# A change to a kernel

A Trainium2 kernel in raw Bass for eight cores. Each change is traced through the code before it is run; then its result is given, and at the end why.

## The reference

~~~python
import jax, jax.numpy as jnp
from jax import lax
import numpy as np
D_MODEL = 1024
BATCH = 8
SEQ = 8192
DEPTH = 1
DEC_BATCH = 16
DEC_SEQ = 32
PAST_LEN = 2048
CHUNK = 64
SGU_CHUNK = 128
N_SGU_HEADS = 4
SGU_WIDTH = D_MODEL // 2
SGU_HEAD_DIM = SGU_WIDTH // N_SGU_HEADS
N_CONV_GROUPS = 4
CONV_WIDTH = D_MODEL // 2
CONV_K = 3
MIX_WIDTH = SGU_WIDTH + CONV_WIDTH
IN_PROJ = 2 * SGU_WIDTH + 3 * CONV_WIDTH
N_MEM = 256
N_MEM_HEADS = 4
MEM_HEAD_DIM = D_MODEL // N_MEM_HEADS
D_FF = -(-8 * D_MODEL // (3 * 256)) * 256
ALPHA = (2.0 * DEPTH) ** 0.25
BETA = (8.0 * DEPTH) ** -0.25
LN_EPS = 1e-5
kernel_name = 'hybrid_sgu_shortconv_memxattn_step'
def _layernorm(x, g, b):
    xf = x.astype(jnp.float32)
    mu = jnp.mean(xf, axis=-1, keepdims=True)
    xc = xf - mu
    var = jnp.mean(jnp.square(xc), axis=-1, keepdims=True)
    return (xc * lax.rsqrt(var + LN_EPS) * g + b).astype(x.dtype)
def _chunk_mask(n):
    idx = jnp.arange(n) // CHUNK
    return idx[None, :] <= idx[:, None]
def _sgu_prompt(u, v, w_s, b_s):
    bsz, s = v.shape[0], v.shape[1]
    n = s // SGU_CHUNK
    w = jnp.where(_chunk_mask(SGU_CHUNK)[None], w_s, 0.0).astype(v.dtype)
    vc = v.reshape(bsz, n, SGU_CHUNK, N_SGU_HEADS, SGU_HEAD_DIM)
    mixed = jnp.einsum('hij,bnjhc->bnihc', w, vc) + b_s.T[None, None, :, :, None]
    return u * mixed.reshape(u.shape)
def _sgu_sample(u, v, w_s, b_s):
    t = v.shape[1]
    w = jnp.where(_chunk_mask(t)[None], w_s[:, :t, :t], 0.0).astype(v.dtype)
    mixed = jnp.einsum('hij,bjhc->bihc', w, v) + b_s[:, :t].T[None, :, :, None]
    return u * mixed
def _layer(x, conv_prev, mem_k, mem_v, sgu_fn,
           w_in, sgu_ln_g, sgu_ln_b, w_s, b_s, w_conv, w_out, ln_mix_g, ln_mix_b,
           w_q, w_mem_o, ln_mem_g, ln_mem_b,
           w_gate, w_up, w_down, ln_ffn_g, ln_ffn_b):
    bsz, s, _ = x.shape
    z = x @ w_in
    u, v, gb, gc, xin = jnp.split(
        z, np.cumsum([SGU_WIDTH, SGU_WIDTH, CONV_WIDTH, CONV_WIDTH]).tolist(), axis=-1)
    u = u.reshape(bsz, s, N_SGU_HEADS, SGU_HEAD_DIM)
    v = _layernorm(v.reshape(bsz, s, N_SGU_HEADS, SGU_HEAD_DIM), sgu_ln_g, sgu_ln_b)
    a_out = sgu_fn(u, v, w_s, b_s).reshape(bsz, s, SGU_WIDTH)
    cx = gc * xin
    cat = jnp.concatenate([conv_prev, cx], axis=1)
    conv = (cat[:, 0:s] * w_conv[0] + cat[:, 1:s + 1] * w_conv[1]
            + cat[:, 2:s + 2] * w_conv[2])
    conv_state = cat[:, -(CONV_K - 1):]
    b_out = gb * conv
    mix = jnp.concatenate([a_out, b_out], axis=-1) @ w_out
    x = _layernorm(ALPHA * x + mix, ln_mix_g, ln_mix_b)
    q = (x @ w_q).reshape(bsz, s, N_MEM_HEADS, MEM_HEAD_DIM)
    sc = jnp.einsum('bshd,bmhd->bhsm', q, mem_k).astype(jnp.float32) * (MEM_HEAD_DIM ** -0.5)
    p = jax.nn.softmax(sc, axis=-1).astype(x.dtype)
    o = jnp.einsum('bhsm,bmhd->bshd', p, mem_v).reshape(bsz, s, D_MODEL)
    x = _layernorm(ALPHA * x + o @ w_mem_o, ln_mem_g, ln_mem_b)
    f = (jax.nn.silu(x @ w_gate) * (x @ w_up)) @ w_down
    x = _layernorm(ALPHA * x + f, ln_ffn_g, ln_ffn_b)
    return x, conv_state, v
def setup_inputs(seed: int = 0) -> dict:
    key = jax.random.key(seed)
    ks = iter(jax.random.split(key, 40))
    nrm = lambda shape, scale: jax.random.normal(next(ks), shape, jnp.float32) * scale
    gain = lambda shape: 1.0 + nrm(shape, 0.01)
    L = DEPTH
    return {
        'x_prompt': nrm((BATCH, SEQ, D_MODEL), 1.0),
        'x_sample': nrm((DEC_BATCH, DEC_SEQ, D_MODEL), 1.0),
        'cache_mem_k': nrm((L, DEC_BATCH, N_MEM, N_MEM_HEADS, MEM_HEAD_DIM), 1.0),
        'cache_mem_v': nrm((L, DEC_BATCH, N_MEM, N_MEM_HEADS, MEM_HEAD_DIM), BETA),
        'state_conv': nrm((L, DEC_BATCH, CONV_K - 1, CONV_WIDTH), 1.0),
        'mem_prompt': nrm((BATCH, N_MEM, D_MODEL), 1.0),
        'w_in': nrm((L, D_MODEL, IN_PROJ), D_MODEL ** -0.5),
        'sgu_ln_g': gain((L, N_SGU_HEADS, SGU_HEAD_DIM)),
        'sgu_ln_b': nrm((L, N_SGU_HEADS, SGU_HEAD_DIM), 0.01),
        'w_s': nrm((L, N_SGU_HEADS, SGU_CHUNK, SGU_CHUNK), SGU_CHUNK ** -0.5),
        'b_s': gain((L, N_SGU_HEADS, SGU_CHUNK)),
        'w_conv': nrm((L, CONV_K, CONV_WIDTH), CONV_K ** -0.5),
        'w_out': nrm((L, MIX_WIDTH, D_MODEL), BETA * MIX_WIDTH ** -0.5),
        'ln_mix_g': gain((L, D_MODEL)),
        'ln_mix_b': nrm((L, D_MODEL), 0.01),
        'w_q': nrm((L, D_MODEL, D_MODEL), D_MODEL ** -0.5),
        'w_mem_k': nrm((L, D_MODEL, D_MODEL), D_MODEL ** -0.5),
        'w_mem_v': nrm((L, D_MODEL, D_MODEL), BETA * D_MODEL ** -0.5),
        'w_mem_o': nrm((L, D_MODEL, D_MODEL), BETA * D_MODEL ** -0.5),
        'ln_mem_g': gain((L, D_MODEL)),
        'ln_mem_b': nrm((L, D_MODEL), 0.01),
        'w_gate': nrm((L, D_MODEL, D_FF), D_MODEL ** -0.5),
        'w_up': nrm((L, D_MODEL, D_FF), D_MODEL ** -0.5),
        'w_down': nrm((L, D_FF, D_MODEL), BETA * D_FF ** -0.5),
        'ln_ffn_g': gain((L, D_MODEL)),
        'ln_ffn_b': nrm((L, D_MODEL), 0.01),
    }
def reference(x_prompt, x_sample, cache_mem_k, cache_mem_v, state_conv, mem_prompt,
              w_in, sgu_ln_g, sgu_ln_b, w_s, b_s, w_conv, w_out, ln_mix_g, ln_mix_b,
              w_q, w_mem_k, w_mem_v, w_mem_o, ln_mem_g, ln_mem_b,
              w_gate, w_up, w_down, ln_ffn_g, ln_ffn_b):
    hp, hs = x_prompt, x_sample
    bp = x_prompt.shape[0]
    mk_p, mv_p, cv_p, cv_s, sv_s = [], [], [], [], []
    for l in range(DEPTH):
        shared = (w_in[l], sgu_ln_g[l], sgu_ln_b[l], w_s[l], b_s[l], w_conv[l], w_out[l],
                  ln_mix_g[l], ln_mix_b[l], w_q[l], w_mem_o[l], ln_mem_g[l], ln_mem_b[l],
                  w_gate[l], w_up[l], w_down[l], ln_ffn_g[l], ln_ffn_b[l])
        mk = (mem_prompt @ w_mem_k[l]).reshape(bp, N_MEM, N_MEM_HEADS, MEM_HEAD_DIM)
        mv = (mem_prompt @ w_mem_v[l]).reshape(bp, N_MEM, N_MEM_HEADS, MEM_HEAD_DIM)
        pad = jnp.zeros((bp, CONV_K - 1, CONV_WIDTH), hp.dtype)
        hp, cp, _ = _layer(hp, pad, mk, mv, _sgu_prompt, *shared)
        hs, cs, vs = _layer(hs, state_conv[l], cache_mem_k[l], cache_mem_v[l], _sgu_sample, *shared)
        mk_p.append(mk); mv_p.append(mv); cv_p.append(cp); cv_s.append(cs); sv_s.append(vs)
    mem_k_prompt = jnp.stack(mk_p)
    mem_v_prompt = jnp.stack(mv_p)
    conv_prompt = jnp.stack(cv_p)
    conv_sample = jnp.stack(cv_s)
    sgu_v_sample = jnp.stack(sv_s)
    return (hp, hs, mem_k_prompt, mem_v_prompt, conv_prompt, conv_sample, sgu_v_sample)
~~~

## The kernel

This version passes the check below. Parts that the changes do not touch are left out, as marked.

~~~python
import contextlib
import numpy as np
import concourse.bass as bass
import concourse.mybir as mybir
from concourse.bass_utils import run_bass_kernel_spmd
F32 = mybir.dt.float32
BF16 = mybir.dt.bfloat16
AF = mybir.ActivationFunctionType
ALU = mybir.AluOpType
D = 1024
DFF = 2816
ALPHA = 2.0 ** 0.25
EPS = 1e-5
NCORES = 8
# ... lines 15 to 32 left out
        self.dma = dma
        self.stream = stream
        self.cnt = 0
class Sched:
# ... lines 37 to 40 left out
    def op(self, eng, fn, reads=(), writes=(), dma=None, extra_deps=()):
# ... lines 42 to 72 left out
    def emit(self, final_wait_eng="sync"):
# ... lines 74 to 98 left out
        with contextlib.ExitStack() as st:
            sems = {e: st.enter_context(nc.semaphore("s_" + e)) for e in COMPUTE}
            dsems = {s: st.enter_context(nc.semaphore("d_" + s)) for s in self.stream_cnt}
            block = st.enter_context(nc.Block())
            for e in QUEUES:
# ... lines 104 to 106 left out
                def body(eng, ops=ops, e=e):
                    waited = {}
                    dwaited = {}
                    for o in ops:
                        best, dmadeps = o.deps
                        for pe_, d in best.items():
                            if waited.get(pe_, 0) < d.sig:
                                eng.wait_ge(sems[pe_], d.sig)
                                waited[pe_] = d.sig
                        for s, c in dmadeps.items():
                            if dwaited.get(s, 0) < c:
# ... lines 118 to 120 left out
                        if o.dma:
# ... lines 122 to 124 left out
                    if e == final_wait_eng:
                        for s, c in self.stream_cnt.items():
                            if dwaited.get(s, 0) < c:
                                eng.wait_ge(dsems[s], c)
# ... lines 129 to 144 stand in the diff
        tab["gu%d" % j] = 4096
    for h in range(2):
        for p, nk in enumerate((8, 8, 6)):
            tab["d%d%d" % (h, p)] = nk * 512
    return tab
SMP = ("q0", "q1", "sk", "sv", "mo0", "mo1")
def sample_tile(NT):
    return min(6, NT - 2)
# ... lines 153 to 164 stand in the diff
        if t < NT - 1:
            sa += ["in_v"]
        sb += ["gu%d" % j for j in range(11)]
        if t < NT - 1:
            sb += DN
        if t + 1 == ST:
            sb += ["mo0", "mo1"]
    return sa + DN[:4], sb + DN[4:]
def build(NT, debug=False):
    nc = bass.Bass("TRN2", target_bir_lowering=False)
    SEQ = NT * 512
# ... lines 176 to 208 left out
    ST = sample_tile(NT)
    with contextlib.ExitStack() as st:
        def T(name, shape, dt):
            return st.enter_context(nc.sbuf_tensor(name, shape, dt))
        rings = [[T("ringA%d" % i, [128, 4096], BF16) for i in range(NA)], [T("ringB%d" % i, [128, 4096], BF16) for i in range(NB)]]
        xbuf = [T("xbuf%d" % i, [128, 4, D], F32) for i in range(2)]
        F = [T("feat%d" % i, [128, 8, 512], BF16) for i in range(2)]
        F1 = T("F1", [128, 8, 512], BF16)
        hT = T("hT", [128, NKF, 512], BF16)
# ... lines 218 to 220 left out
        lng = [T("lng%d" % i, [128, D], F32) for i in range(3)]
# ... lines 222 to 226 left out
        wT = T("wT", [128, 4, 128], BF16)
# ... lines 228 to 252 left out
        S = Sched(nc)
        op = S.op
        B = {}
        def buf(name, excl=False):
            if name not in B:
                B[name] = Buf(name, excl)
            return B[name]
        b_bank = [buf("bank%d" % i, True) for i in range(8)]
        b_rings = [[buf("ringA%d" % i) for i in range(NA)], [buf("ringB%d" % i) for i in range(NB)]]
        b_hT = [buf("hT%d" % i) for i in range(NKF)]
        b_hTs = [buf("hTs%d" % i) for i in range(NKF)]
        b_F1 = [[buf("F1_%d_%d" % (c, s)) for s in range(4)] for c in range(8)]
        b_F1s = [buf("F1s_%d" % c) for c in range(8)]
        clock = [0]
        zone = [range(8)]
        pairs = [(0, 2, 4, 6)]
# ... lines 269 to 292 left out
            turn["row"] += 1
            return row[i], buf("row%d" % i)
        def mm(out, lhsT, rhs, start, stop, reads, writes):
# ... lines 296 to 301 stand in the diff
            s.x, s.bx = xbuf[t % 2][:, j, :], buf("xb%d_%d" % (t % 2, j))
            cols = slice(j * 128, (j + 1) * 128)
# ... lines 304 to 309 stand in the diff
            s.yst = "yst%d_%d" % (t % 2, j)
            s.sample = False
            return s
        def sample_sub():
            s = Sub()
            s.j, s.SP = 4, 64
            s.x, s.bx = xs_sb[:, :], buf("xs_sb")
# ... lines 317 to 322 stand in the diff
            s.yst = "ysts"
            s.sample = True
            return s
        op("gpsimd", lambda e: e.memset(ident[:], 0.0), writes=[buf("ident")])
        op("gpsimd", lambda e: e.affine_select(out=ident[:], in_=ident[:], compare_op=ALU.not_equal, fill=1.0,
                                                base=0, pattern=[[-1, 128]], channel_multiplier=1),
# ... lines 329 to 336 stand in the diff
        op("scalar", lambda e: e.dma_start(out=wst[:, 0:512], in_=wsT), writes=[b_wst], dma="c_ws")
        op("scalar", lambda e: e.dma_start(out=ws2[32:64, 0:512], in_=wsT[0:32, :]), writes=[b_ws2], dma="c_w2")
        op("scalar", lambda e: e.dma_start(out=cs_sb[:].rearrange("p a b -> p (a b)"), in_=cst), writes=[buf("cs_sb")], dma="c_cs")
        op("scalar", lambda e: e.dma_start(out=bsb[:].rearrange("p a b -> p (a b)"), in_=b_s[0:1, :].to_broadcast([128, 512])),
           writes=[buf("bsb")], dma="c_bs")
        def load_ln(i):
            op("scalar", lambda e: e.dma_start(out=lng[i][:], in_=ln_g[i][0:1, :].to_broadcast([128, D])),
               writes=[buf("lng%d" % i)], dma="c_lg%d" % i)
            op("scalar", lambda e: e.dma_start(out=lnb[i][:], in_=ln_b[i][0:1, :].to_broadcast([128, D])),
               writes=[buf("lnb%d" % i)], dma="c_lb%d" % i)
        def load_sample():
            op("scalar", lambda e: e.dma_start(out=xs_sb[:], in_=xs), writes=[buf("xs_sb")], dma="c_xs")
            op("gpsimd", lambda e: e.dma_start(out=FXs[:].rearrange("p a b -> p (a b)"), in_=xsT), writes=[buf("FXs")], dma="xsT")
        wst3 = wst[:, 0:512].rearrange("p (h i) -> p h i", h=4)
        op("vector", lambda e: e.tensor_copy(out=wT[:], in_=wst3), reads=[b_wst], writes=[buf("wT")])
# ... lines 352 to 358 left out
        def gating_bias():
# ... lines 360 to 363 left out
            for h in range(4):
                op("vector", lambda e, h=h: e.scalar_tensor_tensor(out=bss[:, h, :], in0=bk2[:, h * 32:(h + 1) * 32], scalar=cs_sb[:, h, 8:9],
                                                                   in1=bsb[:, h, 0:32], op0=ALU.mult, op1=ALU.add),
                   reads=[bb2, buf("cs_sb"), buf("bsb")], writes=[buf("bss")])
            for h in range(4):
                op("vector", lambda e, h=h: e.scalar_tensor_tensor(out=bsb[:, h, :], in0=bk[:, h * 128:(h + 1) * 128], scalar=cs_sb[:, h, 8:9],
                                                                   in1=bsb[:, h, :], op0=ALU.mult, op1=ALU.add),
# ... lines 371 to 375 left out
        def cast_ahead(n):
            if n in frow:
                r = frow[n]
                op("gpsimd", lambda e: e.dma_start(out=fsc[r], in_=skd if n == "sk" else svd), writes=[buf("fsc%d" % r)], dma="y_" + n)
            else:
# ... lines 381 to 386 stand in the diff
            while loaded[q] <= min(upto, len(seqs[q]) - 1):
                i = loaded[q]
                loaded[q] += 1
# ... lines 390 to 395 stand in the diff
                       reads=[buf("fsc%d" % r)], writes=[bt], dma="r" + sn)
                    continue
                r, nv = prow[n], tab[n]
                uses = sum(x.count(n) for x in seqs)
                times[n] = times.get(n, 0) + 1
                first = min(TURN.get(n, 1), uses)
                if times[n] <= first and n not in early:
                    op("gpsimd", lambda e, tile=tile, r=r, nv=nv: e.dma_start(out=tile[:, 0:nv], in_=wpk[r, :, 0:nv]),
                       writes=[bt], dma="p" + sn)
                    if times[n] == first and uses > first and n[:2] != "mo":
                        back[q, i] = lambda tile=tile, r=r, nv=nv, bt=bt, sn=sn: op(
                            "sync", lambda e: e.dma_start(out=wsc[r, :, 0:nv], in_=tile[:, 0:nv]),
                            reads=[bt], writes=[buf("wsc%d" % r)], dma="w" + sn)
                    continue
                op("sync", lambda e, tile=tile, r=r, nv=nv: e.dma_start(out=tile[:, 0:nv], in_=wsc[r, :, 0:nv]),
                   reads=[buf("wsc%d" % r)], writes=[bt], dma="r" + sn)
        def use_piece(name, q=0, ahead=None):
            i = used[q]
            assert seqs[q][i] == name, (i, seqs[q][i], name)
            used[q] += 1
            if (q, i) in back:
                back.pop((q, i))()
# ... lines 418 to 427 stand in the diff
               writes=[buf("F%d_%d" % (i, j)) for j in range(4)], dma="xT%d" % i)
        def resid_half(s, bk, bb, half, li):
            sl = slice(half * 512, (half + 1) * 512)
            SP, j = s.SP, s.j
            bS = buf("st2_%d_%d" % (li, j))
            op("vector", lambda e: e.scalar_tensor_tensor(out=s.x[0:SP, sl], in0=s.x[0:SP, sl], scalar=ALPHA, in1=bk[0:SP, :],
                                                          op0=ALU.mult, op1=ALU.add), reads=[bb, s.bx], writes=[s.bx])
            op("vector", lambda e: e.bn_stats(out=st2[0:SP, li, j, half * 6:(half + 1) * 6], in_=s.x[0:SP, sl]),
               reads=[s.bx], writes=[bS])
        def ln_rstd(s, li):
            SP, j = s.SP, s.j
            bS, bM, bV, bR = [buf("%s_%d_%d" % (n, li, j)) for n in ("st2", "mv2", "ve2", "rs2")]
# ... lines 440 to 450 left out
        def ln_shift(s, li):
            SP, j = s.SP, s.j
            bR = buf("rs2_%d_%d" % (li, j))
# ... lines 454 to 472 left out
        def x_to_feat(s):
            to_feat(s.row, s.brow, s.SP, s.F0, [s.bF0])
        def proj_resid(s, pcs, src, b_src, li):
            SP = s.SP
            for half in range(2):
                rg, brg = pcs[half]
                brg = brg if isinstance(brg, list) else [brg]
                bk, bb = take()
                order = (0, 4, 1, 5, 2, 6, 7, 3) if li == 0 else range(8)
                for n, kc in enumerate(order):
                    mm(bk[0:SP, :], src[:, kc, :], rg[:, kc * 512:(kc + 1) * 512], n == 0, n == 7, [b_src[kc]] + brg, [bb])
                resid_half(s, bk, bb, half, li)
                give(bb)
            ln_full(s, li)
        def in_v(s, pc):
            rg, brg = pc
            SP, j = s.SP, s.j
            bk, bb = take()
            for kc in range(8):
                mm(bk[0:SP, :], s.FX[:, kc, :], rg[:, kc * 512:(kc + 1) * 512], kc == 0, kc == 7, [s.bFX, brg], [bb])
            s.vbank = bk, bb
        def v_stats(s):
            SP, j = s.SP, s.j
            bk, bb = s.vbank
            bS, bM, bV, bR, bN = [buf("%s_%d" % (n, j)) for n in ("st6", "mv4", "ve4", "rs4", "nm4")]
            for h in range(4):
                op("vector", lambda e, h=h: e.bn_stats(out=st6[0:SP, j, h, :], in_=bk[0:SP, h * 128:(h + 1) * 128]), reads=[bb], writes=[bS])
            for h in range(4):
                op("vector", lambda e, h=h: e.bn_aggr(out=mv4[0:SP, j, h, :], in_=st6[0:SP, j, h, :]), reads=[bS], writes=[bM])
            op("vector", lambda e: e.tensor_scalar(out=ve4[0:SP, j, :], in0=mv4[0:SP, j, :, 1], scalar1=EPS, scalar2=None, op0=ALU.add),
               reads=[bM], writes=[bV])
            op("gpsimd", lambda e: e.tensor_tensor(out=rs4[0:SP, j, :], in0=ve4[0:SP, j, :], in1=mhalf[0:SP, :], op=ALU.pow),
               reads=[bV, buf("mhalf")], writes=[bR])
        def v_norm(s):
            SP, j = s.SP, s.j
            bk, bb = s.vbank
            bM, bR, bN = [buf("%s_%d" % (n, j)) for n in ("mv4", "rs4", "nm4")]
            if not s.sample:
# ... lines 511 to 519 stand in the diff
            op("sync", lambda e: e.dma_start(out=g_[0:64, 0:512], in_=sgu_g[0:1, :].to_broadcast([64, 512])), writes=[bg], dma="c_g")
            op("sync", lambda e: e.dma_start(out=b_[0:64, 0:512], in_=sgu_b[0:1, :].to_broadcast([64, 512])), writes=[bb_], dma="c_b")
            for h in range(4):
                hs = slice(h * 128, (h + 1) * 128)
                op("vector", lambda e, h=h, hs=hs: e.tensor_scalar(out=n_[0:64, hs], in0=bk[0:64, hs], scalar1=mv4[0:64, j, h, 0:1],
                                                                   scalar2=rs4[0:64, j, h:h + 1], op0=ALU.subtract, op1=ALU.mult),
                   reads=[bb, bM, bR], writes=[bn])
            give(bb)
            op("scalar", lambda e: e.activation(out=v_ln_s[:], in_=n_[0:64, 0:512], func=AF.Copy), reads=[bn], writes=[buf("v_lns")])
            op("vector", lambda e: e.tensor_tensor(out=g_[0:64, 0:512], in0=n_[0:64, 0:512], in1=g_[0:64, 0:512], op=ALU.mult),
               reads=[bn, bg], writes=[bg])
            op("vector", lambda e: e.tensor_tensor(out=b_[0:64, 0:512], in0=g_[0:64, 0:512], in1=b_[0:64, 0:512], op=ALU.add),
               reads=[bg, bb_], writes=[bb_])
            op("sync", lambda e: e.dma_start(out=sv_o, in_=b_[0:64, 0:512]), reads=[bb_], dma="o_sv")
# ... lines 534 to 543 stand in the diff
            sg, bsg = take_scr()
            cx, bcx = take_scr()
            acc, bac = take_scr()
            us, bus = take_scr()
            op("vector", lambda e: e.scalar_tensor_tensor(out=sg[:, 0:512].rearrange("p (s i) -> p s i", s=4), in0=b0.rearrange("p (s i) -> p s i", s=4),
                                                          scalar=cs_sb[:, m, 7:8], in1=bsb[:, m:m + 1, :].to_broadcast([128, 4, 128]),
                                                          op0=ALU.mult, op1=ALU.add),
               reads=[bb0, buf("bsb"), buf("cs_sb")], writes=[bsg])
            for g in range(4):
                bk, bb = take()
                bks.append((bk, bb))
                for kc in range(8):
                    w = rg[:, kc * 512 + g * 128:kc * 512 + (g + 1) * 128]
                    mm(bk[:, :], w, FX[:, kc, :], kc == 0, kc == 7, bFX + [brg], [bb])
                    if smp:
                        mm(bs_[:, g * 64:(g + 1) * 64], w, FXs[:, kc, :], kc == 0, kc == 7, [buf("FXs"), brg], [bbs])
                if g == 0:
                    op("scalar", lambda e, bk=bk: e.activation(out=cx[:, 2:514], in_=bk, func=AF.Copy), reads=[bb], writes=[bcx])
            (bgc, bbgc), (bgb, bbgb), (bu, bbu) = bks[1:]
            op("scalar", lambda e: e.activation(out=us[:, 0:512], in_=bu, func=AF.Copy), reads=[bbu], writes=[bus])
            op("vector", lambda e: e.tensor_copy(out=cx[:, 0:2], in_=halo_p[:, m, :]), reads=[buf("halo_p")], writes=[bcx])
            op("vector", lambda e: e.tensor_tensor(out=cx[:, 2:514], in0=bgc, in1=cx[:, 2:514], op=ALU.mult),
               reads=[bbgc, bcx], writes=[bcx])
            op("vector", lambda e: e.tensor_scalar(out=acc[:, 0:512], in0=cx[:, 0:512], scalar1=cs_sb[:, m, 4:5], scalar2=None, op0=ALU.mult),
               reads=[bcx, buf("cs_sb")], writes=[bac])
            for q in (1, 2):
                op("vector", lambda e, q=q: e.scalar_tensor_tensor(out=acc[:, 0:512], in0=cx[:, q:q + 512], scalar=cs_sb[:, m, 4 + q:5 + q],
# ... lines 571 to 580 stand in the diff
            (s1, b1), (s2, b2), (s3, b3), (s4, b4) = [take_scr() for q in range(4)]
            xi_, us_, ac_, sg_ = s2[:, 0:64], s4[:, 0:64], s3[:, 0:64], s1[:, 0:64]
            op("scalar", lambda e: e.activation(out=xi_, in_=bs_[:, 0:64], func=AF.Copy), reads=[bbs], writes=[b2])
            op("scalar", lambda e: e.activation(out=us_, in_=bs_[:, 192:256], func=AF.Copy), reads=[bbs], writes=[b4])
# ... lines 585 to 588 left out
            op("vector", lambda e: e.tensor_tensor(out=cxs[:, :, 2:34], in0=v3(bs_[:, 64:128]), in1=v3(xi_), op=ALU.mult),
               reads=[bbs, b2], writes=[bcs])
            op("vector", lambda e: e.tensor_scalar(out=v3(ac_), in0=cxs[:, :, 0:32], scalar1=cs_sb[:, m, 4:5], scalar2=None, op0=ALU.mult),
# ... lines 592 to 608 left out
        def softmax_rows(s, pair, bb2, r0, r1):
            j = s.j
            bN, bD, bR = buf("nmx%d" % j), buf("den%d" % j), buf("rdn%d" % j)
# ... lines 612 to 623 left out
        def scores(s, pcs):
            pair, got = take(True)
            for (bk, bbk), (rg, brg) in zip(got, pcs):
                brg = brg if isinstance(brg, list) else [brg]
                for kc in range(8):
                    mm(bk[:, :], s.F0[:, kc, :], rg[:, kc * 512:(kc + 1) * 512], kc == 0, kc == 7, [s.bF0] + brg, [bbk])
            s.row, s.brow = take_row()
            bb2 = [b for a, b in got]
            softmax_rows(s, pair, bb2, 0, 128)
            give(*bb2)
        def p_to_feat(s):
            to_feat(s.row, s.brow, s.SP, s.F1, s.bF1)
        def sample_q(s):
            for n in range(2):
                rg, brg = use_piece("q%d" % n)
# ... lines 639 to 646 left out
        def sample_softmax(s):
            rg, brg = use_piece("sk", 0, 1)
# ... lines 649 to 660 left out
        def sample_o(s):
            rg, brg = use_piece("sv")
# ... lines 663 to 676 left out
        def gate_up(t, f, pc, smp):
            rg, brg = pc
# ... lines 679 to 693 left out
            sg, bsg = take_scr()
# ... lines 695 to 697 left out
            if smp:
                s1, b1 = take_scr()
# ... lines 700 to 721 left out
        def down_half(subs, half):
            was, zone[0] = zone[0], range(4)
            bks = [take() for s in subs[:4]]
            zone[0] = (7,)
            bks += [take() for s in subs[4:]]
            zone[0] = was
            def lazy():
                for p in range(3):
                    yield use_piece("d%d%d" % (half, p), 1)
            gen = down_mms(subs, bks, lazy())
            def d(n):
                for _ in range(n):
                    if next(gen) == NKF:
                        for s, (bk, bb) in zip(subs, bks):
                            down_resid(s, bk, bb, half)
                        if half == 0:
                            for s in subs:
                                down_stats(s, 0)
            return d
        def ln3_steps(s):
# ... lines 742 to 745 left out
            def c():
                ln_shift(s, 2)
                op("sync", lambda e: e.dma_start(out=s.y, in_=s.x[0:SP]), reads=[s.bx], dma=s.yst)
            return [a, lambda: ln_scale(s, 2), c]
        def skew(lists):
            out = []
            n = max([len(x) + i for i, x in enumerate(lists)] or [0])
            for k in range(n):
                for i, x in enumerate(lists):
                    if 0 <= k - i < len(x):
                        out.append(x[k - i])
            return out
        KT = hT[:, 0:4, :].rearrange("p a b -> p (a b)").rearrange("p (c m) -> p c m", c=8)
# ... lines 759 to 767 stand in the diff
                    m = q * 2 + i
                    for kc in range(8):
                        mm(bk[:, i * 256:(i + 1) * 256], rg[:, kc * 512 + m * 128:kc * 512 + (m + 1) * 128], memb[:, kc, :],
                           kc == 0, kc == 7, b_mem + [brg], [bb])
                c = n * 4 + q * 2
                sg, bsg = take_scr()
                op("scalar", lambda e, bk=bk, sg=sg: e.activation(out=sg[:, 0:512], in_=bk, func=AF.Copy), reads=[bb], writes=[bsg])
                op("vector", lambda e, bk=bk, c=c: e.tensor_copy(out=KT[:, c:c + 2, :], in_=bk.rearrange("p (c m) -> p c m", c=2)),
                   reads=[bb], writes=bKT)
                give(bb)
                op("sync", lambda e, sg=sg, c=c: e.dma_start(
# ... lines 779 to 785 stand in the diff
                for hh in range(2):
                    for dc in range(2):
                        o = (hh * 2 + dc) * 1024 + dm * 128
                        mm(bk[:, hh * 256:(hh + 1) * 256], rg[:, o:o + 128], KT[:, n * 4 + hh * 2 + dc, :], dc == 0, dc == 1,
                           bKT + [brg], [bb])
                op("scalar", lambda e, bk=bk, dm=dm: e.activation(out=dst[:, dm * 512:(dm + 1) * 512], in_=bk, func=AF.Copy, scale=1.0 / 16.0),
# ... lines 792 to 799 stand in the diff
                bk, bb = take()
                for dc in range(2):
                    kc = h * 2 + dc
                    mm(bk[:, :], KT[:, kc, mc * 128:(mc + 1) * 128], rg[:, kc * 512:(kc + 1) * 512], dc == 0, dc == 1,
                       bKT + [brg], [bb])
                op("scalar" if i % 2 else "vector",
                   (lambda e, bk=bk, i=i: e.activation(out=dst[:, i * 512:(i + 1) * 512], in_=bk, func=AF.Copy)) if i % 2 else
                   (lambda e, bk=bk, i=i: e.tensor_copy(out=dst[:, i * 512:(i + 1) * 512], in_=bk)),
# ... lines 808 to 869 stand in the diff
            if 1 < t < NT:
                steps += [lambda j=j: load_x(t, j) for j in range(4)]
            nf = [0]
# ... lines 873 to 876 left out
            def f(n=1, quiet=False):
                for _ in range(n):
                    if nf[0] == NKF:
                        return
                    if nf[0] % 2 == 0:
                        pcf[0] = use_piece("gu%d" % (nf[0] // 2), 1)
                    gate_up(t - 1, nf[0], pcf[0], smp_f)
                    nf[0] += 1
                    if not quiet:
                        step()
            if t == NT:
                x_to_feat(prev[2])
                x_to_feat(prev[3])
                f(NKF)
                while steps:
                    step()
                pcs = [use_piece(n, 0, 3) for n in DN[:4]] + [use_piece(n, 1) for n in DN[4:]]
                for s in prev:
                    for half in range(2):
                        bk, bb = take()
                        for k in down_mms([s], [(bk, bb)], pcs[half * 3:half * 3 + 3]):
                            pass
                        down_resid(s, bk, bb, half)
                        if half == 0:
                            down_stats(s, 0)
# ... lines 902 to 907 stand in the diff
            x_to_feat(prev[2])
            in_v(subs[0], pc)
            x_to_feat(prev[3])
            in_v(subs[1], pc)
            if smp_f:
                x_to_feat(prev[4])
            v_stats(subs[0])
            v_stats(subs[1])
            v_norm(subs[0])
            f(1, True)
            in_v(subs[2], pc)
            v_norm(subs[1])
            v_stats(subs[2])
            in_v(subs[3], pc)
# ... lines 922 to 938 left out
            if t == NT - 1:
                op("sync", lambda e: e.dma_start(out=cvp_o, in_=halo_p[:].rearrange("p a b -> p (a b)")), reads=[buf("halo_p")], dma="o_cp")
            if smp:
                op("sync", lambda e: e.dma_start(out=cvs_o, in_=halo_s[:].rearrange("p a b -> p (a b)")), reads=[buf("halo_s")], dma="o_cs")
            pc = [use_piece("out0"), use_piece("out1")]
            for j in range(4):
                proj_resid(subs[j], pc, subs[j].F1, subs[j].bF1, 0)
                f(2)
                if j:
                    x_to_feat(subs[j - 1])
            if smp:
                proj_resid(ss, pc, ss.F1, ss.bF1, 0)
# ... lines 951 to 958 stand in the diff
            scores(subs[0], pc)
            x_to_feat(subs[3])
            if smp:
                x_to_feat(ss)
            d(5)
            scores(subs[1], pc)
            d(6)
            p_to_feat(subs[0])
            scores(subs[2], pc)
            d(5)
            p_to_feat(subs[1])
            scores(subs[3], pc)
# ... lines 971 to 976 left out
            pc = [use_piece("vw0"), use_piece("vw1")]
# ... lines 978 to 998 left out
            done, prev = prev, subs + ([ss] if smp else [])
# ... lines 1000 to 1004 left out
    if NT not in _CACHE:
# ... lines 1006 to 1065 left out
def run(inputs, NT):
# ... lines 1067 to 1069 left out
    R = res.results
    y_prompt = np.stack([R[c]["y_prompt"] for c in range(NCORES)]).reshape(NCORES, NT * 512, D)
    y_sample = np.concatenate([R[c]["y_sample"].reshape(2, 32, D) for c in range(NCORES)], axis=0)
    mk = np.stack([R[c]["mem_k_prompt"].reshape(D, 256).T.reshape(256, 4, 256) for c in range(NCORES)])[None]
    mv = np.stack([R[c]["mem_v_prompt"].reshape(D, 256).T.reshape(256, 4, 256) for c in range(NCORES)])[None]
    cvp = np.stack([R[c]["conv_prompt"].reshape(128, 4, 2).transpose(2, 1, 0).reshape(2, 512) for c in range(NCORES)])[None]
    cvs = np.concatenate([R[c]["conv_sample"].reshape(128, 4, 4).transpose(2, 1, 0).reshape(2, 2, 512) for c in range(NCORES)], axis=0)[None]
    sv = np.concatenate([R[c]["sgu_v_sample"].reshape(2, 32, 4, 128) for c in range(NCORES)], axis=0)[None]
# ... lines 1078 to 1081 left out
~~~

## The check

Each version is built for the chip and then run in the instruction-level simulator with its race detector on. The run must end, and the outputs must be finite and agree with the reference within bounds. A version can fail by a data race, a semaphore race, a deadlock, NaN or inf, wrong values, a read of memory that it has not written, or a refusal by the build. The simulator fills memory that was never written with NaN and refuses most reads of bytes that still belong to an earlier tile.

## Change 1, to the kernel above

~~~diff
--- before.py
+++ after.py
@@ -129,16 +129,14 @@
                 getattr(block, e)(body)
 NKF = 22
 NA, NB = 4, 3
-TURN = {"in_v": 2, "out0": 2, "out1": 2}
-TURN.update({"in_c%d" % m: 2 for m in range(4)})
-TURN.update({"gu%d" % j: 2 for j in range(11)})
+TURN = {"gu%d" % j: 1 if j < 5 else 2 for j in range(11)}
 TURN.update({"d%d%d" % (h, p): 3 for h in range(2) for p in range(3)})
 DN = ["d%d%d" % (h, p) for h in range(2) for p in range(3)]
 def piece_table():
     tab = {"in_v": 4096}
     for m in range(4):
         tab["in_c%d" % m] = 4096
-    for nm in ("out", "q", "qT", "mo", "mk", "mv"):
+    for nm in ("out", "q", "qT", "mo", "mk", "mv", "fv"):
         for h in range(2):
             tab["%s%d" % (nm, h)] = 4096
     for j in range(11):
@@ -153,12 +151,13 @@
 def piece_plan(NT):
     ST = sample_tile(NT)
     sa = ["in_v"]
-    sb = []
+    sb = ["mk0", "mk1", "qT0", "qT1", "mv0", "mv1"]
     for t in range(NT):
-        sa += ["in_c%d" % m for m in range(4)] + ["out0", "out1"]
-        if t == 0:
-            sa += ["mk0", "mk1", "qT0", "qT1", "mv0", "mv1", "mo0", "mo1", "in_v"]
-            sb += ["gu%d" % j for j in range(11)] + (DN if NT > 1 else [])
+        if t != 1:
+            sa += ["in_c%d" % m for m in range(4)] + ["out0", "out1"]
+        if t < 2:
+            sa += ["in_v"] if t else ["mo0", "mo1", "fv0", "fv1"]
+            sb += ["gu%d" % j for j in range(11)] + DN
             continue
         sa += ["qk0", "qk1"]
         sa += ["q0", "q1", "vw0", "vw1", "sk", "sv"] if t == ST else ["vw0", "vw1"]
@@ -296,6 +295,10 @@
             op("tensor", lambda e: e.matmul(out, lhsT=lhsT, rhs=rhs, start=start, stop=stop), reads=reads, writes=writes)
         class Sub:
             pass
+        def mixer(t):
+            if t == 1:
+                return hT[:, 12:20, :], [[b_hT[12 + c]] * 4 for c in range(8)]
+            return F1, b_F1
         def main_sub(t, j):
             s = Sub()
             s.j, s.SP = j, 128
@@ -304,6 +307,9 @@
             s.FX = s.F0 = F[t % 2][:, :, cols]
             s.bFX = s.bF0 = buf("F%d_%d" % (t % 2, j))
             s.F1, s.bF1 = F1[:, :, cols], [b_F1[c][j] for c in range(8)]
+            mix, bmix = mixer(t)
+            s.mix, s.bmix = mix[:, :, cols], [bmix[c][j] for c in range(8)]
+            s.v = [(mix[:, 4 + h, cols], bmix[4 + h][j]) for h in range(4)]
             s.hT, s.bhT = hT[:, :, cols], b_hT
             s.y = yp[t * 512 + j * 128:t * 512 + (j + 1) * 128, :]
             s.P, s.bP = Pf[j % 2][:, :], [buf("Pf%d" % (j % 2))]
@@ -317,6 +323,7 @@
             s.FX, s.bFX = FXs[:, :, :], buf("FXs")
             s.F0, s.bF0 = F0s[:, :, :], buf("F0s")
             s.F1, s.bF1 = F1s[:, :, :], b_F1s
+            s.mix, s.bmix = s.F1, s.bF1
             s.hT, s.bhT = hTs[:, :, :], b_hTs
             s.y = ys
             s.P, s.bP = Pf[0][0:64, :], [buf("Pf0")]
@@ -329,8 +336,8 @@
            reads=[buf("ident")], writes=[buf("ident")])
         op("gpsimd", lambda e: e.memset(mhalf[:], -0.5), writes=[buf("mhalf")])
         op("gpsimd", lambda e: e.memset(halo_p[:], 0.0), writes=[buf("halo_p")])
-        memb = rings[1][2][:, 0:2048].rearrange("p (k m) -> p k m", k=8)
-        b_mem = [b_rings[1][2]]
+        memb = lng[2][:].bitcast(BF16).rearrange("p (k m) -> p k m", k=8)
+        b_mem = [buf("lng2")]
         op("gpsimd", lambda e: e.memset(ones[:], 1.0), writes=[buf("ones")])
         wst, b_wst = take_scr()
         ws2, b_ws2 = take_scr()
@@ -381,6 +388,9 @@
                 r = prow[n]
                 early.add(n)
                 op("gpsimd", lambda e: e.dma_start(out=wsc[r], in_=wpk[r]), writes=[buf("wsc%d" % r)], dma="y_" + n)
+        def cast_ahead_for(t):
+            for n in {ST - 3: ("q0", "q1", "sk"), ST - 2: ("sv", "mo0", "mo1")}.get(t, ()) if ST > 3 else {ST - 1: SMP}.get(t, ()):
+                cast_ahead(n)
         loaded = [0, 0]
         used = [0, 0]
         def emit_ring_loads(q, upto):
@@ -390,6 +400,8 @@
                 n = seqs[q][i]
                 slot = i % (NA, NB)[q]
                 tile, bt, sn = rings[q][slot], b_rings[q][slot], "%s%d" % ("ab"[q], slot)
+                if n[:2] == "fv":
+                    continue
                 if n in frow:
                     r = frow[n]
                     op("sync", lambda e, tile=tile, r=r: e.dma_start(out=tile[:], in_=fsc[r]),
@@ -418,10 +430,10 @@
             emit_ring_loads(q, i + ((NA, NB)[q] - 2 + q if ahead is None else ahead))
             slot = i % (NA, NB)[q]
             return rings[q][slot], b_rings[q][slot]
-        def load_x(t, j):
+        def load_x(t, j, after=()):
             i = t % 2
             op("sync", lambda e: e.dma_start(out=xbuf[i][:, j, :], in_=xp[t * 512 + j * 128:t * 512 + (j + 1) * 128, :]),
-               writes=[buf("xb%d_%d" % (i, j))] + ([buf("vwst%d" % (j // 2))] if t == 1 else []), dma="x%d_%d" % (i, j))
+               writes=[buf("xb%d_%d" % (i, j))], dma="x%d_%d" % (i, j), extra_deps=after)
         def load_xT(t):
             i = t % 2
             op("gpsimd", lambda e: e.dma_start(out=F[i][:].rearrange("p a b -> p (a b)"), in_=xT[t]),
@@ -511,9 +523,9 @@
                 op("vector", lambda e: e.scalar_tensor_tensor(out=nm4[:, j, :], in0=mv4[:, j, :, 0], scalar=-1.0, in1=rs4[:, j, :],
                                                               op0=ALU.mult, op1=ALU.mult), reads=[bM, bR], writes=[bN])
                 for h in range(4):
-                    op("scalar", lambda e, h=h: e.activation(out=F1[:, 4 + h, j * 128:(j + 1) * 128], in_=bk[:, h * 128:(h + 1) * 128],
+                    op("scalar", lambda e, h=h: e.activation(out=s.v[h][0], in_=bk[:, h * 128:(h + 1) * 128],
                                                              func=AF.Identity, scale=rs4[:, j, h:h + 1], bias=nm4[:, j, h:h + 1]),
-                       reads=[bb, bR, bN], writes=[b_F1[4 + h][j]])
+                       reads=[bb, bR, bN], writes=[s.v[h][1]])
                 give(bb)
                 return
             (n_, bn), (g_, bg), (b_, bb_) = take_scr(), take_scr(), take_scr()
@@ -534,10 +546,11 @@
         def in_c(t, m, pc, smp):
             rg, brg = pc
             FX, bFX = F[t % 2], [buf("F%d_%d" % (t % 2, j)) for j in range(4)]
+            mix, bmix = mixer(t)
             b0, bb0 = take()
             for j in range(4):
-                mm(b0[:, j * 128:(j + 1) * 128], F1[:, 4 + m, j * 128:(j + 1) * 128], wT[:, m, :], True, True,
-                   [b_F1[4 + m][j], buf("wT")], [bb0])
+                mm(b0[:, j * 128:(j + 1) * 128], mix[:, 4 + m, j * 128:(j + 1) * 128], wT[:, m, :], True, True,
+                   [bmix[4 + m][j], buf("wT")], [bb0])
             bks = []
             if smp:
                 bs_, bbs = take()
@@ -571,10 +584,10 @@
                                                                    in1=acc[:, 0:512], op0=ALU.mult, op1=ALU.add),
                    reads=[bcx, bac, buf("cs_sb")], writes=[bac])
             op("vector", lambda e: e.tensor_copy(out=halo_p[:, m, :], in_=cx[:, 512:514]), reads=[bcx], writes=[buf("halo_p")])
-            op("vector", lambda e: e.tensor_tensor(out=F1[:, 4 + m, :], in0=bgb, in1=acc[:, 0:512], op=ALU.mult),
-               reads=[bbgb, bac], writes=b_F1[4 + m])
-            op("vector", lambda e: e.tensor_tensor(out=F1[:, m, :], in0=sg[:, 0:512], in1=us[:, 0:512], op=ALU.mult),
-               reads=[bsg, bus], writes=b_F1[m])
+            op("vector", lambda e: e.tensor_tensor(out=mix[:, 4 + m, :], in0=bgb, in1=acc[:, 0:512], op=ALU.mult),
+               reads=[bbgb, bac], writes=bmix[4 + m])
+            op("vector", lambda e: e.tensor_tensor(out=mix[:, m, :], in0=sg[:, 0:512], in1=us[:, 0:512], op=ALU.mult),
+               reads=[bsg, bus], writes=bmix[m])
             give(bb0, *[bb for bk, bb in bks])
             if not smp:
                 return
@@ -759,9 +772,9 @@
         bKT = b_hT[0:4]
         flat = lambda a: a.rearrange("p a b -> p (a b)")
         qk_st = [(flat(hT[:, 4 + 8 * n:12 + 8 * n, :]), b_hT[4 + 8 * n:12 + 8 * n]) for n in range(2)]
-        vw_st = [(flat(xbuf[1][:, 2 * n:2 * n + 2, :]).bitcast(BF16), [buf("vwst%d" % n)]) for n in range(2)]
+        vw_st = []
         def mem_proj(pn, dsto, n):
-            rg, brg = use_piece("%s%d" % (pn, n))
+            rg, brg = use_piece("%s%d" % (pn, n), 1)
             for q in range(2):
                 bk, bb = take()
                 for i in range(2):
@@ -779,7 +792,7 @@
                     out=dsto[c * 128:(c + 2) * 128, :].rearrange("(c p) m -> p c m", p=128), in_=sg[:, 0:512].rearrange("p (c m) -> p c m", c=2)),
                    reads=[bsg], dma="o_kv_" + bsg.name)
         def fold_q(n):
-            rg, brg = use_piece("qT%d" % n)
+            rg, brg = use_piece("qT%d" % n, 1)
             dst, bd = qk_st[n]
             for dm in range(8):
                 bk, bb = take()
@@ -792,8 +805,8 @@
                    reads=[bb], writes=[bd[dm]])
                 give(bb)
             op("sync", lambda e: e.dma_start(out=fsc[n], in_=dst), reads=bd, writes=[buf("fsc%d" % n)], dma="fs%d" % n)
-        def fold_o(n):
-            rg, brg = use_piece("mo%d" % n)
+        def fold_o(n, pc):
+            rg, brg = pc
             dst, bd = vw_st[n]
             for i in range(8):
                 h, mc = i // 2, i % 2
@@ -808,62 +821,87 @@
                    reads=[bb], writes=bd)
                 give(bb)
             op("sync", lambda e: e.dma_start(out=fsc[2 + n], in_=dst), reads=bd, writes=[buf("fsc%d" % (2 + n))], dma="fs%d" % (2 + n))
+        def last_mm():
+            return [S.q["tensor"][-1]]
         load_xT(0)
-        emit_ring_loads(0, 2)
+        emit_ring_loads(0, 0)
+        load_xT(1)
+        emit_ring_loads(0, 3)
         op("gpsimd", lambda e: e.dma_start(out=memb, in_=memT.rearrange("p (k m) -> p k m", k=8)), writes=b_mem, dma="mem")
+        emit_ring_loads(1, 1)
         gating_bias()
-        pc = use_piece("in_v")
-        for j in range(4):
-            vs = [main_sub(0, j)] if j == 0 else vs + [main_sub(0, j)]
-            in_v(vs[j], pc)
-            v_stats(vs[j])
-            if j:
-                v_norm(vs[j - 1])
-        v_norm(vs[3])
+        s0, s1 = [[main_sub(t, j) for j in range(4)] for t in range(2)]
+        pc = use_piece("in_v", 0, 3)
+        both = s0 + s1
+        for i, s in enumerate(both):
+            in_v(s, pc)
+            v_stats(s)
+            if i:
+                v_norm(both[i - 1])
+        v_norm(both[7])
+        load_ln(0)
         for m in range(4):
-            in_c(0, m, use_piece("in_c%d" % m), False)
-            if m == 0:
-                load_ln(0)
-                for j in range(4):
-                    load_x(0, j)
-        pc = [use_piece("out0"), use_piece("out1")]
-        subs = [main_sub(0, j) for j in range(4)]
-        for j in range(4):
-            proj_resid(subs[j], pc, subs[j].F1, subs[j].bF1, 0)
-            if j > 1:
-                x_to_feat(subs[j - 2])
+            pc = use_piece("in_c%d" % m, 0, 3)
+            for t in range(2):
+                in_c(t, m, pc, False)
+                if m == t:
+                    for j in range(4):
+                        load_x(t, j, last_mm())
+        emit_ring_loads(1, 2)
+        pc = [use_piece("out0", 0, 3), use_piece("out1", 0, 3)]
+        def out(s):
+            proj_resid(s, pc, s.mix, s.bmix, 0)
+        out(s0[0])
+        out(s0[1])
+        out(s0[2])
+        x_to_feat(s0[0])
+        out(s0[3])
+        x_to_feat(s0[1])
         mem_proj("mk", mk_o, 0)
-        x_to_feat(subs[2])
+        x_to_feat(s0[2])
+        out(s1[0])
+        x_to_feat(s0[3])
         mem_proj("mk", mk_o, 1)
-        x_to_feat(subs[3])
+        out(s1[1])
         load_ln(1)
         fold_q(0)
+        x_to_feat(s1[0])
+        out(s1[2])
+        x_to_feat(s1[1])
+        out(s1[3])
+        x_to_feat(s1[2])
         fold_q(1)
         zone[0] = range(4, 8)
-        scores(subs[0], qk_st)
-        scores(subs[1], qk_st)
+        scores(s0[0], qk_st)
+        x_to_feat(s1[3])
+        scores(s0[1], qk_st)
         mem_proj("mv", mv_o, 0)
-        p_to_feat(subs[0])
-        scores(subs[2], qk_st)
-        p_to_feat(subs[1])
+        p_to_feat(s0[0])
+        scores(s0[2], qk_st)
+        p_to_feat(s0[1])
         mem_proj("mv", mv_o, 1)
-        scores(subs[3], qk_st)
-        p_to_feat(subs[2])
-        zone[0] = range(8)
-        fold_o(0)
-        p_to_feat(subs[3])
-        fold_o(1)
-        load_xT(1)
-        emit_ring_loads(1, 1)
+        scores(s0[3], qk_st)
+        p_to_feat(s0[2])
+        pc = [use_piece("mo%d" % n) for n in range(2)]
+        for n in range(2):
+            tile, bt = use_piece("fv%d" % n)
+            vw_st.append((tile[:, :], [bt]))
+        fold_o(0, pc[0])
+        p_to_feat(s0[3])
+        fold_o(1, pc[1])
+        pairs[0] = (0, 2)
         for j in range(4):
-            proj_resid(subs[j], vw_st, subs[j].F1, subs[j].bF1, 1)
-            if j > 1:
-                x_to_feat(subs[j - 2])
+            proj_resid(s0[j], vw_st, s0[j].F1, s0[j].bF1, 1)
+            if j:
+                p_to_feat(s1[j - 1])
+            scores(s1[j], qk_st)
+            if j:
+                x_to_feat(s0[j - 1])
+        p_to_feat(s1[3])
         load_ln(2)
-        for j in range(4):
-            load_x(1, j)
         load_sample()
-        prev, done = subs, []
+        zone[0], pairs[0] = range(8), (0, 2, 4, 6)
+        prev, done = s0, []
         for t in range(1, NT + 1):
             smp, smp_f = t == ST, t == ST + 1
             steps = skew([ln3_steps(s) for s in done])
@@ -902,6 +940,21 @@
                     for g in ln3_steps(s):
                         g()
                 break
+            if t == 1:
+                x_to_feat(prev[3])
+                f(4)
+                for j in range(4):
+                    proj_resid(s1[j], vw_st, s1[j].F1, s1[j].bF1, 1)
+                    f(3)
+                    if j in (1, 2):
+                        x_to_feat(s1[j - 1])
+                f(NKF)
+                load_xT(2)
+                cast_ahead_for(t)
+                for half in range(2):
+                    down_half(prev, half)(NKF)
+                done, prev = prev, s1
+                continue
             subs = [main_sub(t, j) for j in range(4)]
             ss = sample_sub() if smp else None
             pc = use_piece("in_v")
@@ -951,8 +1004,7 @@
             f(NKF)
             if t < NT - 1:
                 load_xT(t + 1)
-            for n in {ST - 3: ("q0", "q1", "sk"), ST - 2: ("sv", "mo0", "mo1")}.get(t, ()) if ST > 3 else {ST - 1: SMP}.get(t, ()):
-                cast_ahead(n)
+            cast_ahead_for(t)
             d = down_half(prev, 0)
             zone[0], pairs[0] = (6,) if smp_f else (6, 7), (4,)
             pc = [use_piece("qk0"), use_piece("qk1")]
~~~

### Trace

1. Hunks in order.
- `TURN` loses `in_v`, `in_c`, `out`; `gu0..4` become 1. `piece_table` gains `fv0/fv1`.
- `piece_plan`: ring B now starts `mk, qT, mv`; ring A gets `mo0, mo1, fv0, fv1` and a single `in_v` for t = 1.
- `mixer(t)`: tile 1 mixes in `hT[:, 12:20]`; `s.mix`, `s.bmix`, `s.v` are added.
- `memb` moves from ring B slot 2 to `lng[2]`.
- `cast_ahead_for` wraps the old loop.
- `emit_ring_loads` skips `fv`.
- `load_x` takes extra dependences and drops `vwst`.
- `v_norm` and `in_c` write through `mix`.
- `vw_st` becomes a list filled from ring tiles; `mem_proj` and `fold_q` use ring B; `fold_o` receives its piece.
- The prologue runs tiles 0 and 1 together; `pairs[0]` and `zone[0]` change; the loop gets a t == 1 branch.

2. Ring B. Indices: mk0 0, mk1 1, qT0 2, qT1 3, mv0 4, mv1 5, gu0 6. With three slots the slots are 0,1,2,0,1,2,0. The code uses them in the order mk0, mk1, qT0, qT1, mv0, mv1, each with the default distance, 2. Using mk1 (i = 1) emits index 3 into slot 0, whose mk0 matmuls have already been emitted. Using mv0 emits gu0 into slot 0 after `fold_q(1)`. Each piece is finished before its slot is reloaded, so this ring is sound.

3. `memb` in `lng[2]`: 1024 fp32 are 4096 bytes, which is 2048 bf16, equal to 8 x 256. `b_mem` is `buf("lng2")`, the name `load_ln(2)` writes. Its last reader is `mem_proj("mv", mv_o, 1)`, before `load_ln(2)`. Closed.

4. Does the tile 1 mixer clash with the folded weights? `qk_st[1]` is `hT[:, 12:20]`, the same chunks as `mixer(1)`. The last reader of the mixer data is `out(s1[3])`; `fold_q(1)` comes two lines later. `qk_st[0]` occupies 4..11 and `KT` 0..3, disjoint from it. The buffers are the same `b_hT[12 + c]`, so the tracked dependences cover the overwrite.

5. `F1` is shared by s0 and s1 for probabilities. In the loop, j = 1: `proj_resid(s0[1], ...)` then `p_to_feat(s1[0])` writes columns 0..127, which `proj_resid(s0[0])` has already read. j = 3 writes columns of s0[2], also read. After the loop `p_to_feat(s1[3])` follows `proj_resid(s0[3])`. Sound.

6. Plan of ring A, by hand. `sa = ["in_v"]` is index 0. t = 0 adds in_c0..in_c3 at 1..4, out0 5, out1 6, then mo0 7, mo1 8, fv0 9, fv1 10. t = 1 adds in_v 11. t = 2 adds in_c0 12, in_c1 13. With `slot = i % (NA, NB)[q]` and NA = 4: mo0 slot 3, mo1 slot 0, fv0 slot 1, fv1 slot 2, in_v slot 3, in_c0 slot 0.

7. Early trips of that ring. `use_piece("in_v", 0, 3)` loads up to 3. in_c0 (i = 1, ahead 3) emits index 4 into slot 0, after all eight `in_v` matmul groups have been emitted. in_c1 emits out0 into slot 1 after both tiles have used in_c0. in_c3 (i = 4) emits up to 7, which puts mo0 into slot 3 after in_c2 is done. out0 (i = 5) emits mo1 into slot 0 after in_c3. out1 (i = 6) emits up to 9, and index 9 is fv0: `if n[:2] == "fv": continue`. So `loaded[0]` is 10, and out0/out1 keep slots 1 and 2. These trips hold.

8. What happens at the fold? The lines are `pc = [use_piece("mo%d" % n) for n in range(2)]`, then for n in 0, 1 `tile, bt = use_piece("fv%d" % n)`, and only then `fold_o(0, pc[0])`. No `ahead` is given, so the distance is `(NA, NB)[q] - 2 + q` = 2.
- mo0, i = 7: upto 9, nothing new.
- mo1, i = 8: upto 10, index 10 is fv1 and is skipped; `loaded[0]` is 11.
- fv0, i = 9: upto 11. Index 11 is `in_v`, slot 3. A load `op("sync", ... tile[:, 0:nv], in_=wsc[r...])` with `writes=[bt]`, bt = ringA3, is emitted.
- fv1, i = 10: upto 12. Index 12 is `in_c0`, slot 0, loaded over ringA0.

9. Which data does `fold_o` then read? `pc[0]` is `rings[0][3]` and `pc[1]` is `rings[0][0]`. Both reloads precede `fold_o` in program order. Its matmuls read `rg[:, kc * 512:(kc + 1) * 512]` with `bKT + [brg]`. The scheduler derives dependences from recorded order, so the matmuls wait for the newest writer of ringA3, the `in_v` load, and for the `in_c0` load on ringA0. `mo0` and `mo1` have no reader before they are overwritten.

10. Could the reload be something other than a true overwrite? `TURN.get("in_v", 1)` is 1 and this is the second load, so it takes the `wsc` branch. The row was written by the `back` entry popped when `in_v` was first used, and it holds 4096 finite bf16 per partition. `in_c0` is the same case. The data is complete and ordered, hence neither a race nor an unwritten read.

11. Consequence. `vw_st[0]` and `vw_st[1]` become mem-V times slices of `w_in` rather than of `w_mem_o`. They feed `proj_resid(s0[j], vw_st, ...)` and the same for s1, and are stored by `fold_o` to `fsc[2 + n]`, from which the later pieces `vw0/vw1` appear to be loaded (the `frow` table is left out). The residual of the memory attention is wrong in `y_prompt`, with magnitudes of order one. The layernorms keep it finite.

12. Do the scratch slots 1 and 2 survive until the t == 1 branch? Their next pieces are indices 13 and 14. `loaded[0]` stays 13 until `use_piece("in_v")` at t = 2, after `proj_resid(s1[j], vw_st, ...)`. That part holds.

13. Rows. In the last prologue loop `x_to_feat(s0[j-1])` reads a row taken four `take_row` calls back, counting its own, if `ln_full` takes one. Four rows would be needed; the modulus is in omitted lines, so this stays undecided and is not relied upon.

14. The t == 1 branch: `done` is empty, `prev` is s0, and `gate_up(0, ...)` reads `F[0]`. `load_xT(2)` rewrites `F[0]` only after `f(NKF)`. s1[2] and s1[3] go to features at t = 2 through `prev[2]` and `prev[3]`. Pieces `gu` and `DN` appear once per tile in ring B. Order is consistent.

15. Weighing: every dependence points backwards in recorded order, so no cycle appears, and no operand looks illegal. The certain fault is the early reload of slots 3 and 0 before `fold_o`. It happens on every schedule and is ordered, so it should surface as finite wrong prompt outputs.

Verdict before the run: it gives wrong values (chance of passing: 4 in 100).

### Result

The version gave wrong values.

~~~text
output 0 (8, 8192, 1024): relative error 6.495e-02 (under 2e-2 is asked for); farthest at (0, 6422, 921): 1.7412399053573608 for 2.3282690048217773
output 1 (16, 32, 1024): relative error 2.314e-03 (under 2e-2 is asked for); farthest at (10, 18, 802): 1.192930817604065 for 1.1803706884384155
output 2 (1, 8, 256, 4, 256): relative error 2.348e-03 (under 2e-2 is asked for); farthest at (0, 3, 254, 2, 6): 0.6281509399414062 for 0.6158917546272278
output 3 (1, 8, 256, 4, 256): relative error 2.348e-03 (under 2e-2 is asked for); farthest at (0, 3, 72, 1, 79): -1.4556676149368286 for -1.448356032371521
output 4 (1, 8, 2, 512): relative error 3.399e-03 (under 2e-2 is asked for); farthest at (0, 3, 1, 25): -3.282771587371826 for -3.262133836746216
output 5 (1, 16, 2, 512): relative error 3.362e-03 (under 2e-2 is asked for); farthest at (0, 10, 0, 322): 3.0965702533721924 for 3.0687975883483887
output 6 (1, 16, 32, 4, 128): relative error 2.360e-03 (under 2e-2 is asked for); farthest at (0, 6, 0, 3, 96): 0.6337595582008362 for 0.6454485058784485
~~~

## Trying a fix

Step 8 found it: output 0's relative error of 6.495e-02, farthest at row 6422 in tile 12, fits folded weights built from reloaded ringA3 and ringA0. Both `fv` uses must load nothing past index 10; indices 11 and 12 belong after `fold_o(1, pc[1])`.

~~~diff
--- before.py
+++ after.py
@@ -885,9 +885,10 @@
         pc = [use_piece("mo%d" % n) for n in range(2)]
         for n in range(2):
-            tile, bt = use_piece("fv%d" % n)
+            tile, bt = use_piece("fv%d" % n, 0, 0)
             vw_st.append((tile[:, :], [bt]))
         fold_o(0, pc[0])
         p_to_feat(s0[3])
         fold_o(1, pc[1])
+        emit_ring_loads(0, 12)
         pairs[0] = (0, 2)
         for j in range(4):
~~~

With distance 0 the two `fv` uses emit nothing, so `fold_o` reads `mo0` and `mo1`. The loads of `in_v` and `in_c0` then wait for those matmuls, and `loaded[0]` still reaches 13 before the loop. No space is added. The remaining risk is a fault hidden so far, such as the row modulus left undecided in step 13; the farthest error lying in tile 12 speaks against one in tiles 0 and 1. Chance of passing: 91 in 100.

The patched version passed the check.

The pass confirms that the reload before the folds was the fault behind output 0; the patched version was not run on a chip. The patch cures it and keeps the shared prologue and both `fv` slots. The `in_v` load into slot 3 needs only `fold_o(0, pc[0])` recorded before it, so `emit_ring_loads(0, 11)` could stand there. The distance 0 is what removes the fault: without the added call, `use_piece("in_v")` at t = 2 would emit indices 11 to 13 itself. No run tested the two changed lines apart. That the farthest error lay in tile 12 said little about tiles 0 and 1, since it names only one element; the pass is what speaks for them.

## Why change 1 failed

`use_piece` loads ahead by index and does not know that a tile returned earlier is still unread. With four slots and a distance of 2, use i + 2 reloads the slot of piece i, so a held piece survives one further use at the default distance and no more.

Before the change, `fold_o` called `use_piece` itself, directly before its matmuls, and `vw_st` lay in `xbuf[1]`, so no placeholder advanced the ring. The scheduler's body is left out, so that it takes the last recorded writer is an inference; the ordered, finite result and the pass after reordering fit it.

Outputs 2 and 3 never use `w_mem_o`, and the sample in output 1 takes its own `sv`, `mo0` and `mo1`. A chip would be harmed too: the wrong order is in the program.

The trace in hindsight. The verdict before the run was right, by the right cause; steps 8 and 9 decided it. Step 11 is false in "with magnitudes of order one". By the input scales, the attention output is near 0.06 per element, the true projection near 0.037 and the wrong one near 0.06. The difference is about 0.07 against a residual near 1.19, a ratio of about 0.06, close to the error reported; the farthest element is off by about 0.59.

Step 14 is loose in putting `DN` wholly in ring B: for the last tile `return sa + DN[:4], sb + DN[4:]` puts four of the six pieces in ring A, which the t == NT branch uses in the same order, so nothing follows from it. Step 13 rested on left-out lines (the row count); the patched version keeps that order and passes. Step 11 also rested on the omitted `frow` table; the place of the farthest row supports the reuse of the stored fold.

To carry over. When ring pieces are held in a list and used after further `use_piece` calls, placeholder entries included, list each call's load index and slot and check that none reaches a held slot before its last reader is recorded.
